# A change to a kernel

A Trainium2 kernel in Tile. Each change is traced through the code before it is run; then its result is given, and at the end why.

## The inputs

From the reference program:

~~~python
D_MODEL = 1024
BATCH = 1
SEQ = 512
DEPTH = 2
GRID_W = 64
CTX_LEN = 256
EPS = 1e-6
N_REC = (DEPTH + 1) // 2
N_ATT = DEPTH // 2
A_HEADS = 4
A_KEY = 128
A_VAL = D_MODEL // (2 * A_HEADS)
A_QK = A_HEADS * A_KEY
A_V = A_HEADS * A_VAL
B_HEADS = 4
B_VAL = D_MODEL // (2 * B_HEADS)
B_KEY = B_VAL // 2
B_QK = B_HEADS * B_KEY
B_V = B_HEADS * B_VAL
B_GATE_RANK = 16
GLA_GATE_NORM = 16.0
LA_CHUNK = 32
REC_WIDTHS = (A_QK, A_QK, A_QK, A_V, A_V, B_QK, B_QK, B_V, B_GATE_RANK, B_GATE_RANK, B_V)
REC_IN = sum(REC_WIDTHS)
REC_OUT = A_V + B_V
C_HEAD_DIM = 64
C_HEADS = D_MODEL // C_HEAD_DIM
C_KV_HEADS = 4
C_Q = C_HEADS * C_HEAD_DIM
C_KV = C_KV_HEADS * C_HEAD_DIM
WINDOW = 128
ATT_BLOCK = 128
ROPE_BASE = 10000.0
FFN_HIDDEN = -(-(8 * D_MODEL) // (3 * 256)) * 256
kernel_name = 'hybrid_hgrn2_gla_swa_dit_block'
_drawn_inputs = setup_inputs
def setup_inputs(seed: int = 0) -> dict:
    key = jax.random.key(seed)
    ks = jax.random.split(key, 19)
    def nrm(k, shape, fan_in, gain=1.0):
        return jax.random.normal(k, shape, jnp.float32) * (gain * fan_in ** -0.5)
    return {
        'x': jax.random.normal(ks[0], (BATCH, SEQ, D_MODEL), jnp.float32),
        'c': jax.random.normal(ks[1], (BATCH, D_MODEL), jnp.float32),
        'ctx': jax.random.normal(ks[2], (BATCH, CTX_LEN, D_MODEL), jnp.float32),
        'c_ctx': jax.random.normal(ks[3], (D_MODEL,), jnp.float32),
        'ada_w': nrm(ks[4], (DEPTH, D_MODEL, 6 * D_MODEL), D_MODEL, 0.5),
        'ada_b': 0.02 * jax.random.normal(ks[5], (DEPTH, 6 * D_MODEL), jnp.float32),
        'norm_g': 1.0 + 0.05 * jax.random.normal(ks[6], (DEPTH, 4, D_MODEL), jnp.float32),
        'rec_w_in': nrm(ks[7], (N_REC, D_MODEL, REC_IN), D_MODEL),
        'rec_w_out': nrm(ks[8], (N_REC, REC_OUT, D_MODEL), REC_OUT),
        'rec_lb_logits': 0.5 * jax.random.normal(ks[9], (N_REC + 1, 2, A_QK), jnp.float32),
        'rec_w_g2': nrm(ks[10], (N_REC, 2, B_GATE_RANK, B_QK), B_GATE_RANK),
        'rec_b_g2': 0.1 * jax.random.normal(ks[11], (N_REC, 2, B_QK), jnp.float32),
        'rec_gn_a': 1.0 + 0.05 * jax.random.normal(ks[12], (N_REC, A_VAL), jnp.float32),
        'rec_gn_b': 1.0 + 0.05 * jax.random.normal(ks[13], (N_REC, B_VAL), jnp.float32),
        'att_w_qkv': nrm(ks[14], (N_ATT, D_MODEL, C_Q + 2 * C_KV), D_MODEL),
        'att_w_o': nrm(ks[15], (N_ATT, C_Q, D_MODEL), C_Q),
        'att_sink': 0.5 * jax.random.normal(ks[16], (N_ATT, C_HEADS), jnp.float32),
        'ffn_w_in': nrm(ks[17], (DEPTH, D_MODEL, 2 * FFN_HIDDEN), D_MODEL),
        'ffn_w_out': nrm(ks[18], (DEPTH, FFN_HIDDEN, D_MODEL), FFN_HIDDEN),
    }
def setup_inputs(seed=0):
    import zlib
    import numpy as np
    out = dict(_drawn_inputs(seed))
    spreads = {}
    factors = {'rec_lb_logits': 6.447,
     'rec_b_g2': 5.602,
     'rec_gn_a': 5.418,
     'rec_gn_b': 5.057,
     'att_sink': 8.0}
    for name, (base, spread) in spreads.items():
        noise = np.random.default_rng([zlib.crc32(name.encode()), seed]).standard_normal(out[name].shape)
        drawn = base * np.exp(spread * noise) if base else spread * noise
        out[name] = __import__('jax').numpy.asarray(drawn.astype(out[name].dtype))
    for name, factor in factors.items():
        out[name] = (out[name] * factor).astype(out[name].dtype)
    return out
~~~

## The kernel

This version passes the check below. Parts that the changes do not touch are left out, as marked.

~~~python
from contextlib import ExitStack
import numpy as np
import concourse.bass as bass
import concourse.tile as tile
from concourse import mybir
from concourse._compat import with_exitstack
from concourse.tile_scheduler_rust import get_on_chip_tiles_read_by_instruction as tiles_read
from concourse.tile_scheduler_rust import get_on_chip_tiles_written_by_instruction as tiles_written
F32 = mybir.dt.float32
F32R = mybir.dt.float32r
U8 = mybir.dt.uint8
AF = mybir.ActivationFunctionType
# ... lines 13 to 15 left out
P = 128
KD = 8
NT_L, NT_C = 512, 256
CH = 64
HID = 22
# ... lines 21 to 37 left out
def block_kernel(ctx, tc, plan, xT, cT, vecs, w2, cst, atm, rope, ada, rec_a, rec_v, rec_g, rec_o, qk_w, v_w, wo_w, ff_in, ff_out, out):
    nc = tc.nc
    mm = nc.tensor.matmul
    base = ctx.enter_context(tc.tile_pool(name="base", bufs=1))
    wp = ctx.enter_context(tc.tile_pool(name="wp", bufs=1))
    up = ctx.enter_context(tc.tile_pool(name="up", bufs=1))
    state = {"pools": [], "n": 0}
    def uid(s):
        state["n"] += 1
        return f"{s}{state['n']}"
# ... lines 48 to 50 left out
    def ut(shape, dt=F32, name="u"):
        return slot(up, "u", shape, dt, name)
    hpool = {}
    def ht(shape, name):
        if hpool.get("n", 0) > 0:
            hpool["n"] -= 1
            return slot(hpool["p"], "h", shape, F32R, name)
        return ut(shape, F32R, name=name)
    NH2 = SLOTS["h"]
    HS = (slice(0, 256), slice(256, 512))
    SPL = 6
    DV, DY = True, False
    WB = 3
    WS = 2
# ... lines 65 to 81 left out
    SL, SC = Stream("l", NT_L), Stream("c", NT_C)
# ... lines 83 to 91 left out
    cfg = {"hi": "p", "lo": "d", "n": 0, "pri": 0, "evp": 150, "ll": False}
    def wload(src, n):
        with ExitStack() as es:
            if cfg["pri"]:
                es.enter_context(tc.high_priority(offset=cfg["pri"]))
            raw = wp.tile([P, 1024], F32, name=uid("raw"), tag="raw", bufs=WB + 1)
            nc.sync.dma_start(out=raw[:, :n], in_=src)
            hi = wp.tile([P, 1024], F32R, name=uid("whi"), tag="whi", bufs=WB)
            lo = wp.tile([P, 1024], F32R, name=uid("wlo"), tag="wlo", bufs=WB)
            q = cfg["n"]
            cfg["n"] += 1
            if cfg["hi"][q % len(cfg["hi"])] == "p":
                nc.gpsimd.tensor_scalar(hi[:, :n], raw[:, :n], 1.0, 0.0, ALU.mult, ALU.add)
            else:
                nc.scalar.copy(hi[:, :n], raw[:, :n])
            (nc.gpsimd if cfg["lo"][q % len(cfg["lo"])] == "p" else nc.vector).tensor_sub(
                lo[:, :n], raw[:, :n], hi[:, :n].bitcast(F32))
        return hi, lo
    def whold(src, n=1024):
        out_ = []
        with ExitStack() as es:
            if cfg["pri"]:
                es.enter_context(tc.high_priority(offset=cfg["pri"]))
            raw = wp.tile([P, 1024], F32, name=uid("raw"), tag="raw", bufs=WB + 1)
            nc.sync.dma_start(out=raw[:, :n], in_=src)
            for i in range(0, n, 512):
                w = min(512, n - i)
                c = slice(i, i + w)
                hi, lo = ht([P, 512], "kwh")[:, :w], ht([P, 512], "kwl")[:, :w]
# ... lines 121 to 126 left out
                (nc.gpsimd if cfg["lo"][q % len(cfg["lo"])] == "p" else nc.vector).tensor_sub(lo, raw[:, c], hi.bitcast(F32))
                out_.append((hi, lo))
        return out_
    def wparts(src, n, key, hold):
        if hold is None:
            return [wload(src, n) + (n // 128,)]
        if key not in hold:
            hold[key] = [(hi, lo, min(4, (n - 512 * i) // 128)) for i, (hi, lo) in enumerate(whold(src, n))]
        return hold[key]
    def gemm_a(ps, wparts, ahi, alo, st, sl=slice(None)):
        acc3(ps, wparts, [(ch(ahi, st, k)[:, sl], ch(alo, st, k)[:, sl]) for k in range(sum(w[2] for w in wparts))])
    def acc3(ps_, wparts, act):
        ws = [(hi[:, j * 128 : (j + 1) * 128], lo[:, j * 128 : (j + 1) * 128]) for hi, lo, nk in wparts for j in range(nk)]
        q = []
        for (wh, wl), (ah, al) in zip(ws, act):
            q += [(wh, ah), (wl, ah)] if cfg["ll"] else [(wh, ah), (wh, al), (wl, ah)]
        if cfg["ll"]:
            q += [(wh, al) for (wh, _), (_, al) in zip(ws, act)]
        for i, (a, b) in enumerate(q):
            mm(ps_, a, b, start=(i == 0), stop=(i == len(q) - 1))
    def gemm_b(ps, whalves, ahi, alo, st, tt):
        t = slice(tt * 128, (tt + 1) * 128)
        kp = KD // len(whalves)
        for k in range(KD):
            hi, lo = whalves[k // kp]
# ... lines 152 to 159 left out
    def ps(tag, shape=(P, 512)):
        c = PC[tag]
        if c in SLOTS:
            return slot(pmm, c, list(shape), F32, "ps_" + tag)
        return pmm.tile(list(shape), F32, name=uid("ps_" + tag), tag=tag, bufs=PB[tag])
# ... lines 165 to 174 left out
    def psg():
        t = rr["tags"][rr["i"] % len(rr["tags"])]
        rr["i"] += 1
        return ps(t)
# ... lines 179 to 183 left out
    def ada_gen(l, parts, dst, hfs=(0, 1)):
# ... lines 185 to 192 left out
        for i, (part, hf) in enumerate(prods):
            for q in range(4):
                for j in range(2):
                    raw = arx[0]()
# ... lines 197 to 209 left out
        for i, (part, hf) in enumerate(prods):
# ... lines 211 to 218 left out
        for hf in [slice(4 * h, 4 * h + 4) for h in hfs]:
# ... lines 220 to 225 left out
    class Acc:
        def __init__(self, st, dve=False):
# ... lines 228 to 233 left out
        def add(self, src, sl, sv=None, own=False):
# ... lines 235 to 257 left out
    def rstd_bc(acc, sl):
        st = acc.st
        n = (sl.stop - sl.start) // P
        with ExitStack() as es:
            if 0:
                es.enter_context(tc.high_priority(offset=0))
            pst = ps("tr")
            for i in range(n):
                t0 = sl.start + i * 128
                src = [t[:, r, t0 : t0 + 128] for t, s_ in zip(acc.t, acc.seen) for r in range(st.r) if (t0, r) in s_]
                src += [t[:, r, t0 - a.start : t0 - a.start + 128] for t, a in acc.extra if a.start <= t0 < a.stop
                        for r in range(t.shape[1])]
                for q, v in enumerate(src):
                    mm(pst[:, i : i + 1], v, ones, start=(q == 0), stop=(q == len(src) - 1))
            sd = sm(4, "sd")
            nc.scalar.activation(sd[:, :n], pst[:, :n], AF.Sqrt, bias=epsc, scale=1.0 / 1024.0)
            rs = sm(4, "rs")
            nc.vector.reciprocal(rs[:, :n], sd[:, :n])
            bc = ps("tr")
            for i in range(n):
                mm(bc[:, i * 128 : (i + 1) * 128], rs[:, i : i + 1].to_broadcast([P, P]), ident, start=True, stop=True)
        return bc[:, : n * P].unsqueeze(1).to_broadcast([P, st.r, n * P])
# ... lines 280 to 282 left out
    def full(st):
        return slice(0, st.nt)
    def sumsq(tiles, st):
        a = Acc(st)
        for t in tiles:
            a.add(t, full(st))
        return a
    def norm_mod(tiles, acc, G, sh, j, u, sl, st=None):
        if acc is not None:
            st = acc.st
            bc = rstd_bc(acc, sl)
            yield
        late = []
        key = uid("nm") if 1 else None
        def low(i, t):
            if acc is None and 0:
                follow(key, nc.vector.tensor_sub(u[1][i][:, :, sl], t, u[0][i][:, :, sl].bitcast(F32)))
                return
            for r in range(st.r):
                k = i * st.r + r
                follow(key, nc.vector.scalar_tensor_tensor(u[1][i][:, r, sl], t[:, r, :], sh[:, j, k : k + 1],
                                                           u[0][i][:, r, sl].bitcast(F32), ALU.add, ALU.subtract))
        for i in range(st.ntile):
            t = ut([P, st.r, st.nt], name="nt")[:, :, sl] if acc is not None else tiles[i][:, :, sl]
            for r in range(st.r):
                k = i * st.r + r
                g_ = G[:, j, k : k + 1]
                if acc is not None:
                    follow(key, nc.vector.scalar_tensor_tensor(t[:, r, :], tiles[i][:, r, sl], g_, bc[:, r, :],
                                                               ALU.mult, ALU.mult))
                elif 0:
                    nc.scalar.activation(t[:, r, :], t[:, r, :], AF.Identity, bias=sh[:, j, k : k + 1], scale=g_)
                    continue
                else:
                    follow(key, nc.vector.tensor_scalar(t[:, r, :], t[:, r, :], g_, None, ALU.mult))
                nc.scalar.activation(u[0][i][:, r, sl], t[:, r, :], AF.Identity, bias=sh[:, j, k : k + 1])
            if acc is None and 0:
                nc.scalar.copy(u[0][i][:, :, sl], t)
            late.append((i, t))
            if len(late) > 1:
                low(*late.pop(0))
            yield
        for v_ in late:
            low(*v_)
        yield
    def residual(tiles, ys, yacc, gg, j, xacc, sl, pat=""):
        st = yacc.st
        bc = rstd_bc(yacc, sl)
        key = uid("res") if 1 else None
        yield
        for i in range(st.ntile):
            y = ys[i][:, :, sl]
            p_ = pat and pat[i] == "p"
            if p_:
                for r in range(st.r):
                    k = i * st.r + r
                    follow(key, nc.vector.scalar_tensor_tensor(y[:, r, :], y[:, r, :], gg[:, j, k : k + 1], bc[:, r, :],
                                                               ALU.mult, ALU.mult))
                follow(key, nc.gpsimd.tensor_add(tiles[i][:, :, sl], tiles[i][:, :, sl], y))
            else:
                follow(key, nc.vector.tensor_mul(y, y, bc))
            for r in range(0 if p_ else st.r):
                k = i * st.r + r
                follow(key, nc.vector.scalar_tensor_tensor(tiles[i][:, r, sl], y[:, r, :], gg[:, j, k : k + 1],
                                                    tiles[i][:, r, sl], ALU.mult, ALU.add))
            if xacc is not None:
                xacc.add(tiles[i][:, :, sl], sl, None, i >= st.ntile - 0)
            yield
    def new_u(st, alloc=None):
        return tuple([(alloc or ut)([P, st.r, st.nt], F32R, name="u" + n_) for _ in range(st.ntile)] for n_ in "hl")
    def evac_y(st, m, p_, ys, yacc, sl):
        with tc.high_priority(offset=cfg["evp"]):
            nc.scalar.copy(ch(ys, st, m)[:, sl], p_)
            yacc.add(p_, sl, m % st.r, m >= KD - 0)
    def new_ys(st, name="y"):
        return [ut([P, st.r, st.nt], name=name) for _ in range(st.ntile)]
    def proj_out(st, src, nparts, a, ys, yacc, ms, sl):
        n = sl.stop - sl.start
        for m in ms:
            parts = []
            for q in range(nparts):
                s_, w = src(m, q)
                hi, lo = wload(s_, w)
                parts.append((hi, lo, w // 128))
            p_ = psg()[:, :n]
            gemm_a(p_, parts, a[0], a[1], st, sl)
            evac_y(st, m, p_, ys, yacc, sl)
# ... lines 370 to 383 stand in the diff
            s = ut([P, st.nt], name="fs")[:, :n]
            with tc.high_priority(offset=cfg["evp"]):
                nc.scalar.activation(s, pg[0], AF.Silu)
                nc.vector.tensor_mul(s, s, pg[1])
# ... lines 388 to 536 stand in the diff
        for m in ms:
            parts = []
            for a in range(0, nk, 8):
                b = min(nk, a + 8)
                parts += wparts(ff_out[l, m, :, (k0 + a) * 128 : (k0 + b) * 128], (b - a) * 128, (m, a),
                                hold if m in keep else None)
            p_ = psg()[:, :n]
            gemm_a(p_, parts, h[0], h[1], SL, sl)
            y = ys[m][:, 0, sl]
            with tc.high_priority(offset=150):
                if first:
                    nc.scalar.copy(y, p_)
                else:
                    nc.vector.tensor_add(y, y, p_)
                if last:
                    yacc.add(y, sl, 0, m >= KD - 0)
            yield
    def ffn_src(l):
        def src(m, q):
            a, b = (0, 1024, 2048, 2816)[q : q + 2]
            return ff_out[l, m, :, a:b], b - a
        return src
    def ffn_out(st, l, h, ys, yacc, ms, sl):
        return proj_out(st, ffn_src(l), 3, h, ys, yacc, ms, sl)
# ... lines 561 to 567 stand in the diff
                pass
    def seq(*gens):
        for g in gens:
            yield from g
    def call(f):
        f()
        yield
    def merge(main, side, ratio):
        acc = 0.0
        for _ in main:
            acc += ratio
            while acc >= 1.0:
                acc -= 1.0
                next(side, None)
            yield
        yield from side
    lbm, lb, oml = (base.tile([P, 8], F32, name=n) for n in ("lbm", "lb", "oml"))
    e0, e1 = base.tile([P, 8], F32, name="lbe0"), base.tile([P, 8], F32, name="lbe1")
    nc.vector.tensor_max(lbm, vec("lb0"), vec("lb1"))
    nc.vector.tensor_sub(e0, vec("lb0"), lbm)
    nc.vector.tensor_sub(e1, vec("lb1"), lbm)
    nc.scalar.activation(e0, e0, AF.Exp)
    nc.scalar.activation(e1, e1, AF.Exp)
    nc.vector.tensor_add(e1, e0, e1)
    nc.vector.reciprocal(e1, e1)
    nc.vector.tensor_mul(lb, e0, e1)
    nc.vector.tensor_scalar(oml, lb, -1.0, 1.0, ALU.mult, ALU.add)
    V0 = ExitStack()
    gp = V0.enter_context(tc.tile_pool(name="gp", bufs=1))
    nx = [NX]
    def xt(shape, dt, name):
        if nx[0] > 0:
            nx[0] -= 1
            return gp.tile(shape, dt, name=uid(name), tag="ux", bufs=NX)
        return ut(shape, dt, name=name)
    FC, FL = full(SC), full(SL)
    ada0 = {}
    G1 = None
    uc = new_u(SC)
    if 0:
        arx[0] = lambda: gp.tile([P, 512], F32, name=uid("ar"), tag="ux", bufs=NX)
    ul = new_u(SL, xt)
    xl0, xl0n = [], []
    def pre_lat():
        xl0.extend(load_x(SL, xT))
        a_ = sumsq(xl0, SL)
        yield
        if 1:
            bc = rstd_bc(a_, FL)
            for i in range(SL.ntile):
                t = ut([P, 1, 512], name="nt")
                nc.vector.tensor_mul(t, xl0[i], bc)
                xl0n.append(t)
                yield
        else:
            xl0n.append(a_)
    XE = 0
    adat[0] = "mm"
# ... lines 626 to 629 left out
    bc0 = rstd_bc(xca, FC)
# ... lines 631 to 635 left out
    if 1:
        drain(ada_gen(0, (1, 0), ada0, (0,)))
        G1 = scale_vec(ada0[1], ng(0, 0), True, None, (0,))
        if XE == 1:
            drain(pre_lat())
        adat[0] = "mm"
        drain(ada_gen(0, (1, 0), ada0, (1,)))
        scale_vec(ada0[1], ng(0, 0), True, G1, (1,))
    else:
        if XE == 1:
            drain(pre_lat())
        drain(ada_gen(0, (1, 0), ada0))
        G1 = scale_vec(ada0[1], ng(0, 0), True)
# ... lines 649 to 655 left out
    drain(norm_mod(xcn, None, G1, ada0[0], 1, uc, FC, st=SC))
# ... lines 657 to 672 left out
    H = (slice(0, 64), slice(64, 128))
# ... lines 674 to 677 left out
    def proj_one(st, idx, u):
        hi, lo = wload(rec_a[idx], 1024)
        p_ = psg()[:, : st.nt]
# ... lines 681 to 700 left out
        for st in (SC, SL):
# ... lines 702 to 741 left out
        for hf in range(2):
# ... lines 743 to 753 left out
        p_ = proj_one(st, 16, u)
        with tc.high_priority(offset=cfg["evp"]):
# ... lines 756 to 828 left out
    def kv_of(kT, v, c):
        kv = ps("kv")
        lo = 64 * (c % 2)
# ... lines 832 to 845 left out
        return gp.tile([P, 4, CH], F32, name=uid("T"), tag="T", bufs=6)
# ... lines 847 to 857 left out
        nc.scalar.activation(ss, ss, AF.Sqrt, bias=epsc, scale=1.0 / 128.0)
# ... lines 859 to 861 left out
    def gla_a(st):
# ... lines 863 to 867 left out
        T = [None] * npair
        ob = [None] * npair
        ss = base.tile([P, npair, 4], F32, name=uid("oss"), tag=f"oss{st.name}", bufs=2)
        for d in (1, 0):
# ... lines 872 to 905 left out
            R = carry.get(("A", d), (None,))[0]
            for tt in range(npair) if d == 0 else range(npair - 1, -1, -1):
# ... lines 908 to 916 left out
                for s in (0, 1) if d == 0 else (1, 0):
# ... lines 918 to 921 left out
                    if not (is_l and c == (n - 1 if d == 0 else 0)):
                        kv3 = kv_of(kT, f.vA, c)
                        R = ut([P, 4, 128], name="R")
# ... lines 925 to 964 left out
    def gla_b_feat(st):
# ... lines 966 to 1005 left out
        f0, f1 = H
# ... lines 1007 to 1018 left out
    def gla_b(st):
# ... lines 1020 to 1023 left out
        f0, f1 = H
# ... lines 1025 to 1048 left out
        for tt in range(npair):
            T = [new_t(), new_t()]
# ... lines 1051 to 1053 left out
            for c in (2 * tt, 2 * tt + 1):
# ... lines 1055 to 1058 left out
                else:
                    s_ = ut([P, 4, 128], name="SBf")
# ... lines 1061 to 1085 left out
    def gate_y(st, g, y):
# ... lines 1087 to 1093 left out
        for tt in range(st.ntok):
# ... lines 1095 to 1100 left out
            for h in range(4):
                hs, ts_ = slice(h * 128, (h + 1) * 128), slice(tt * 128, (tt + 1) * 128)
                yh, yl = ch(y[0], st, g * 4 + h)[:, ts_], ch(y[1], st, g * 4 + h)[:, ts_]
                nc.scalar.copy(yh, tr[:, hs])
                nc.vector.tensor_sub(yl, tr[:, hs], yh.bitcast(F32))
            yield
    def rec_out(st, y, ys, yacc):
        gn = vec("gn")
        for m in range(KD):
            raw = wp.tile([P, 1024], F32, name=uid("raw"), tag="raw", bufs=WB + 1)
            nc.sync.dma_start(out=raw, in_=rec_o[m])
            hi = wp.tile([P, 1024], F32R, name=uid("whi"), tag="whi", bufs=WB)
            lo = wp.tile([P, 1024], F32R, name=uid("wlo"), tag="wlo", bufs=WB)
            for g in range(2):
                s = slice(g * 512, (g + 1) * 512)
                nc.scalar.mul(hi[:, s], raw[:, s], gn[:, g : g + 1])
                nc.vector.scalar_tensor_tensor(lo[:, s], raw[:, s], gn[:, g : g + 1], hi[:, s].bitcast(F32),
                                               ALU.mult, ALU.subtract)
            p_ = psg()[:, : st.nt]
            gemm_a(p_, [(hi, lo, KD)], y[0], y[1], st)
# ... lines 1121 to 1123 left out
    rr["tags"] = ["mm", "mm", "kv", "kv", "kv"]
    def setpri(v):
        cfg["pri"] = v
# ... lines 1127 to 1130 left out
    def late(f):
        yield from f()
    cfg["pri"] = 0
    SH = 0
    zside = iter(())
    if SH:
# ... lines 1137 to 1139 left out
        drain(seq(ga, rec_v_group(SC, 0, uc)))
    else:
        rest = iter(())
        ga = rec_group_a(SC, uc)
        for i in range(6):
            cfg["pri"] = 0 if i < 4 else 0
            next(ga)
        cfg["pri"] = 200
        drain(merge(seq(ga, rec_v_group(SC, 0, uc)), norm_lat0(), 0.7))
    rr["tags"] = ["mm"]
    engines("rb")
    rr["tags"] = ['mm']
    drain(merge(seq(rest, rec_group_b(SC, uc), rec_v_group(SC, 1, uc), rec_group_g(SC, uc)), seq(gla_a(SC), gla_b_feat(SC)), 2.8))
    engines("la")
    adat[0] = 'kv'
    rr["tags"] = ['mm', 'mm', 'kv']
    ycs, yoc, yac = new_u(SC), new_ys(SC), Acc(SC)
    drain(merge(merge(seq(rec_v_group(SL, 0, ul)) if SH else seq(rec_group_a(SL, ul), rec_v_group(SL, 0, ul)), ada_gen(0, (2, 4, 3, 5), ada0), 1.8),
                seq(gla_b(SC), gate_y(SC, 0, ycs), gate_y(SC, 1, ycs), rec_out(SC, ycs, yoc, yac)), 2.0))
    gg1 = scale_vec(ada0[2], ng(0, 1), False)
    G2 = scale_vec(ada0[4], ng(0, 2), True)
    gg2 = scale_vec(ada0[5], ng(0, 3), False)
    uc2 = new_u(SC)
    def ctx_mid():
        nonlocal xc
        xc = load_x(SC, cT)
        xa = Acc(SC, DV)
        yield from residual(xc, yoc, yac, gg1, 1, xa, FC, {'ln1': 'pppppppp', 'lw1': 'dpdpdpdp', 'lw0': 'pdddpddd', 'la0': 'dpdpdpdd', 'la1': 'dpdpdpdd', 'ln0': 'dddpdddp', 'cm': 'pdddpddd', 'lm': 'dddpdddp'}.get("cm", ""))
        yield from norm_mod(xc, xa, G2, ada0[3], 1, uc2, FC)
    ada1 = {}
    side = {"a": lambda: seq(gla_a(SL), gla_b_feat(SL), ctx_mid()),
            "b": lambda: seq(gla_a(SL), ctx_mid(), gla_b_feat(SL)),
            "c": lambda: seq(merge(gla_a(SL), ctx_mid(), 0.3), gla_b_feat(SL)),
            "d": lambda: seq(ctx_mid(), gla_a(SL), gla_b_feat(SL))}["c"]()
    engines("lb")
    rr["tags"] = ['mm']
    main_ = seq(rec_group_b(SL, ul), rec_v_group(SL, 1, ul), rec_group_g(SL, ul))
    if 0 == 0:
        drain(merge(main_, side, 3.6))
    else:
        drain(merge(merge(main_, side, 3.6), ada_gen(1, (0, 1, 2, 3, 4, 5)[:0], ada1), 1.5))
    yls, yol, yal = new_u(SL), new_ys(SL), Acc(SL)
    hc = new_h(SC)
    engines("ci")
    rr["tags"] = ["mm", "mm", "kv"]
    drain(merge(ffn_in(SC, 0, uc2, hc, range(HID), FC), seq(gla_b(SL), gate_y(SL, 0, yls), gate_y(SL, 1, yls)), 0.8))
    engines("ro")
    drain(rec_out(SL, yls, yol, yal))
    V0.close()
# ... lines 1189 to 1203 stand in the diff
    xca = Acc(SC, DV)
    adat[0] = "o"
    GA = 13
    hl0 = new_h(SL, GA)
    side = seq(residual(xc, yc2, ya2, gg2, 1, xca, FC, {'ln1': 'pppppppp', 'lw1': 'dpdpdpdp', 'lw0': 'pdddpddd', 'la0': 'dpdpdpdd', 'la1': 'dpdpdpdd', 'ln0': 'dddpdddp', 'cm': 'pdddpddd', 'lm': 'dddpdddp'}.get("c2", "")), ada_gen(1, tuple([0, 1, 2, 3, 4]), ada1))
# ... lines 1209 to 1218 stand in the diff
    drain(merge(lat_ffn0(), side, 0.7))
    G1 = scale_vec(ada1[1], ng(1, 0), True)
    uc3 = new_u(SC)
    hold_o = {}
    po = lambda ms, sl: out_part(0, hl0, GA, HID - GA, yl2, yla2, ms, sl, False, True, hold_o, [5, 6])
    engines("lo")
    drain(merge(po(range(SPL), FL), norm_mod(xc, xca, G1, ada1[0], 1, uc3, FC), 1.0))
    KVW = {}
    def kv_weights():
        for idx in (8, 9):
            KVW[idx] = whold(qk_w[idx])
            yield
        KVW["v"] = []
        for q in range(2):
            KVW["v"] += whold(v_w[q])
            yield
    engines("kw")
    hpool["n"] = NH2
    kp = 2
    if kp == 0:
        drain(kv_weights(), po(range(SPL, KD), HS[0]))
    elif kp == 1:
        drain(po(range(SPL, KD), HS[0]), kv_weights())
    elif kp == 2:
        drain(merge(po(range(SPL, KD), HS[0]), kv_weights(), 1.5))
    engines("lo2")
    xla = Acc(SL, DV)
    u3 = new_u(SL)
    def lat_next(h):
        yield from residual(xl, yl2, yla2, gg2, 0, xla, HS[h], {'ln1': 'pppppppp', 'lw1': 'dpdpdpdp', 'lw0': 'pdddpddd', 'la0': 'dpdpdpdd', 'la1': 'dpdpdpdd', 'ln0': 'dddpdddp', 'cm': 'pdddpddd', 'lm': 'dddpdddp'}.get("ln%d" % h, ""))
        yield from norm_mod(xl, xla, G1, ada1[0], 0, u3, HS[h])
    if "kv" == "po0":
        drain(ada_gen(1, tuple([]), ada1))
    drain(merge(po(range(SPL, KD), HS[1]), lat_next(0), 6.0))
    if "kv" == "po":
        drain(ada_gen(1, tuple([]), ada1))
# ... lines 1255 to 1262 left out
    def kcols(t, kv, c0, n):
        if c0 < 256:
            return (KCH, KCL)[t][kv // 2][:, kv % 2, c0 : c0 + n]
        return (KLH, KLL)[t][kv][:, c0 - 256 : c0 - 256 + n]
    swap = [i ^ 1 for i in range(32)]
    def k_stack(src, m, c0, n):
        for h in range(2):
            kv = 2 * m + h
            a = src[64 * h : 64 * h + 64, :n]
            own, oth = slice(64 * h, 64 * h + 64), slice(64 - 64 * h, 128 - 64 * h)
            kh, kl = kcols(0, kv, c0, n), kcols(1, kv, c0, n)
            nc.scalar.copy(kh[own], a)
            nc.scalar.copy(kh[oth], a)
# ... lines 1276 to 1286 left out
    def qk_proj(idx, u, st, sl):
        w = [(hi, lo, 4) for hi, lo in KVW[idx]] if idx in KVW else [wload(qk_w[idx], 1024) + (KD,)]
        p_ = psg()[:, : sl.stop - sl.start]
        gemm_a(p_, w, u[0], u[1], st, sl)
        return p_
    def v_proj(st, u, tts, t0):
        for tt in tts:
            p_ = psg()[:, :256]
            gemm_b(p_, KVW["v"], u[0], u[1], st, tt)
            nc.scalar.copy(VT[t0 + tt], p_)
            yield
    def kv_ctx():
        for m in range(2):
            p_ = qk_proj(8 + m, uc3, SC, FC)
            kc = ut([P, 256], name="kc")
            nc.scalar.copy(kc, p_)
            k_stack(kc, m, 0, 256)
            yield
        yield from v_proj(SC, uc3, range(2), 0)
    def kv_lat(h):
        for m in range(2):
            y = roped(qk_proj(8 + m, u3, SL, HS[h]), HS[h])
# ... lines 1309 to 1324 left out
    drain(merge(seq(kv_ctx(), kv_lat(0)) if 1 else seq(kv_lat(0), kv_ctx()), lat_next(1), 2.5))
    adat[0] = "o"
    if "kv" == "kv":
        drain(ada_gen(1, tuple([]), ada1))
# ... lines 1329 to 1336 left out
    def att(b, kv):
# ... lines 1338 to 1350 left out
        nk = 128 * len(ktiles)
        mx = [sm(4, "mx") for _ in banks]
        Ps = []
        for g in range(4):
            q = QS[kv * 4 + g][:, b * 128 : (b + 1) * 128]
            pt_ = ap_.tile([P, 640], F32, name=uid("P"), tag="P", bufs=NP)
            p0 = 0
            for bi, bk in enumerate(banks):
                sc = ps("kv")
                o0 = 0
                for c0, w in bk:
                    mm(sc[:, o0 : o0 + w], q, kcols(0, kv, c0, w), start=True, stop=False)
                    mm(sc[:, o0 : o0 + w], q, kcols(1, kv, c0, w), start=False, stop=True)
                    o0 += w
                nc.vector.tensor_tensor_reduce(pt_[:, p0 : p0 + o0], sc[:, :o0], am[bi], 1.0, -3.0e38,
                                               ALU.add, ALU.max, mx[bi][:, g : g + 1])
                p0 += o0
            Ps.append(pt_)
            yield
        sk = vec("sink", kv * 4, kv * 4 + 4)
# ... lines 1371 to 1375 left out
        nc.vector.tensor_scalar(nm, mx, -1.0, None, ALU.mult)
        for g in range(4):
            nc.scalar.activation(Ps[g][:, :nk], Ps[g][:, :nk], AF.Exp, bias=nm[:, g : g + 1],
# ... lines 1379 to 1384 left out
        for g in range(4):
            e_ = "pppp"[g]
            if e_ == "a":
                nc.scalar.mul(Ps[g][:, :nk], Ps[g][:, :nk], rd[:, g : g + 1])
            else:
                (nc.gpsimd if e_ == "p" else nc.vector).tensor_scalar(Ps[g][:, :nk], Ps[g][:, :nk], rd[:, g : g + 1], 0.0, ALU.mult, ALU.add)
        yield "a"
        o = ps("o")
        for j, kt in enumerate(ktiles):
            tr = ps("tr")
# ... lines 1395 to 1399 left out
            else:
                nc.scalar.copy(t_, tr)
            for i in range(2):
                mm(o[64 * i : 64 * i + 64, :256], VT[kt][:, kv * 64 : kv * 64 + 64], t_[:, 256 * i : 256 * i + 256],
                   start=(j == 0), stop=(j == len(ktiles) - 1))
            yield
        cs = slice((b % 2) * 128, (b % 2) * 128 + 128)
        o3 = o[:, :256].rearrange("p (g t) -> p g t", g=2)
        oh = OT[b // 2][0][kv][:, :, cs]
        nc.scalar.copy(oh, o3)
        nc.vector.tensor_sub(OT[b // 2][1][kv][:, :, cs], o3, oh.bitcast(F32))
        yield
    def piped(units, depth):
        live = []
        for u_ in units:
            g_ = att(*u_)
            for t in g_:
                yield
                if t == "a":
                    break
            live.append(g_)
            if len(live) > depth:
                yield from live.pop(0)
        yield from seq(*live)
    AD = 0
    rr["tags"] = ["mm"]
    if "kv" == "q":
        drain(ada_gen(1, tuple([]), ada1))
    engines("at")
    drain(merge(piped([(b, kv) for kv in (0, 1) for b in (0, 1)], AD), q_lat(range(4, 8)), 0.09))
    drain(piped([(b, kv) for kv in (2, 3) for b in (0, 1)], AD))
    yw, ywa, xla1 = new_ys(SL), Acc(SL, DY), Acc(SL, DV)
    hold_w = {}
    def wo(h):
        for m in range(KD):
            p_ = psg()[:, :256]
# ... lines 1436 to 1448 stand in the diff
    engines("wo")
    drain(merge(wo(1), lat_next2(0), 2.5))
    adat[0] = 'o'
    drain(ada_gen(1, tuple([5]), ada1))
    gg2b = scale_vec(ada1[5], ng(1, 3), False)
    P1.close()
    rr["tags"] = ["mm", "mm", "kv", "kv", "kv"]
    H3 = ctx.enter_context(tc.tile_pool(name="h2b", bufs=1))
    hpool["p"], hpool["n"] = H3, NH2
    GB = 13
    hl1 = new_h(SL, GB)
# ... lines 1460 to 1472 stand in the diff
    pf = lambda ms, sl: out_part(1, hl2, GB, HID - GB, yf, yfa, ms, sl, False, True, hold_p, [])
    engines("fo")
    SPT = 5
    drain(pf(range(SPT), FL), pf(range(SPT, KD), HS[0]))
    def last(h):
        for i, _ in enumerate(residual(xl, yf, yfa, gg2b, 0, None, HS[h], {'ln1': 'pppppppp', 'lw1': 'dpdpdpdp', 'lw0': 'pdddpddd', 'la0': 'dpdpdpdd', 'la1': 'dpdpdpdd', 'ln0': 'dddpdddp', 'cm': 'pdddpddd', 'lm': 'dddpdddp'}.get("la%d" % h, ""))):
            if i > 0:
                nc.sync.dma_start(out=out[:, i - 1, HS[h]], in_=xl[i - 1][:, 0, HS[h]])
            yield
    drain(merge(pf(range(SPT, KD), HS[1]), last(0), 3.0))
    drain(last(1))
_OUT_SHAPE = (P, KD, NT_L)
def _layout(inp):
    f = lambda n: np.ascontiguousarray(np.asarray(inp[n], dtype=np.float32))
    cols = lambda v: v.reshape(-1, P).T
    A = {}
    A["xT"] = f("x")[0].T.reshape(KD, P, NT_L).transpose(1, 0, 2)
    A["cT"] = f("ctx")[0].T.reshape(KD, P, NT_C).transpose(1, 0, 2)
    v = np.zeros((P, VEC_W), np.float32)
    def put(n, a):
        v[:, VEC[n][0] : VEC[n][1]] = a
    put("c", np.stack([cols(f("c")[0]), cols(f("c_ctx"))], axis=2).reshape(P, 16))
    put("adab", np.concatenate([cols(f("ada_b")[l]) for l in range(2)], axis=1))
    put("ng", cols(f("norm_g").reshape(-1)))
    lbl = f("rec_lb_logits")
    put("lb0", cols(lbl[0].reshape(-1)))
    put("lb1", cols(lbl[1].reshape(-1)))
    bg = f("rec_b_g2")[0].reshape(2, 4, 64)
    put("bg2", bg.transpose(0, 2, 1).reshape(P, 4))
    put("gn", np.stack([f("rec_gn_a")[0], f("rec_gn_b")[0]], axis=1))
    put("sink", np.broadcast_to(f("att_sink")[0][None, :], (P, 16)))
    A["vecs"] = v
    w2 = np.zeros((32, 4, 2, 64), np.float32)
    g2 = f("rec_w_g2")[0].reshape(2, 16, 4, 64)
    w2[0:16, :, 0] = g2[0]
# ... lines 1508 to 1519 left out
    L = np.where(kj >= qi, 0.0, -1e30)
    R = np.where(kj <= qi, 0.0, -1e30)
    z = np.zeros((P, P))
    A["atm"] = np.concatenate([z, z, L, z, R, z, z, z, R], axis=1).astype(np.float32)
    t = np.arange(NT_L)
    half = 32
    inv = (10000.0 ** (-np.arange(0, half, 2, dtype=np.float32) / half)).astype(np.float32)
    ang = np.concatenate([(t // 64)[:, None].astype(np.float32) * inv, (t % 64)[:, None].astype(np.float32) * inv], axis=-1)
    cs, sn = np.cos(ang).T, np.sin(ang).T
# ... lines 1529 to 1542 left out
    half_k = lambda s: np.stack([np.stack([kxm(w[q * 512 : (q + 1) * 512, s + hf * 256 : s + hf * 256 + 256])
                                           for q in range(2)]) for hf in range(2)])
# ... lines 1545 to 1551 left out
    wo = f("att_w_o")[0].reshape(4, 2, 2, 64, 1024).transpose(0, 2, 1, 3, 4).reshape(1024, 1024)
    A["wo_w"] = mt(wo)
    fi = f("ffn_w_in")
    A["ff_in"] = np.stack([np.stack([mt(fi[l][:, :2816]), mt(fi[l][:, 2816:])], axis=1) for l in range(2)])
# ... lines 1556 to 1558 left out
_INS = ["xT", "cT", "vecs", "w2", "cst", "atm", "rope", "ada", "rec_a", "rec_v", "rec_g", "rec_o", "qk_w", "v_w",
        "wo_w", "ff_in", "ff_out"]
# ... lines 1561 to 1569 left out
        for i, (name, tiles) in enumerate(uses):
# ... lines 1571 to 1598 left out
def kernel(**inputs):
# ... lines 1600 to 1603 left out
    def program(plan, trace_only=False):
        nc = _bacc.Bacc("TRN2", target_bir_lowering=False, num_devices=1)
        args = [nc.dram_tensor(f"in_{n}_dram", arr[n].shape, mybir.dt.from_np(arr[n].dtype), kind="ExternalInput").ap()
                for n in _INS]
        args.append(nc.dram_tensor("out_0_dram", _OUT_SHAPE, F32, kind="ExternalOutput").ap())
# ... lines 1609 to 1635 left out
~~~

## The check

Each version is built for the chip and then run in the instruction-level simulator with its race detector on. The run must end, and the outputs must be finite and agree with the reference within bounds. A version can fail by a data race, a semaphore race, a deadlock, NaN or inf, wrong values, a read of memory that it has not written, or a refusal by the build. The simulator fills memory that was never written with NaN and refuses most reads of bytes that still belong to an earlier tile. Tile gives a tile its slot at its first write; tiles of one tag take their slots in the order in which the code first writes them, while other ready work may be reordered; a deadlock over slots is found when the kernel is built. The race detector takes semaphore waits and drains, with what follows from them, as order. Queue order serves between TensorE's matmuls and transposes, except in the row-tile case below; on another engine it does not order a compute instruction's write after an earlier compute instruction's read, whatever the distance. It also counts as data races, when nothing orders them, two engines on one PSUM bank and 32-partition quadrant, reads included; two matmuls from different row tiles of one tiling mode into one bank and quadrant; and two Pool instructions in which different Q7 cores both read or both write the same 16 partitions, the cores being counted from each operand's start partition. A wait on an engine's compute instruction covers its earlier compute instructions. Most reads of SBUF or PSUM bytes last written under another tensor's name are refused, padding included.

## Change 1, to the kernel above

~~~diff
--- before.py
+++ after.py
@@ -370,14 +370,14 @@
             yield
     def new_h(st, n=HID):
         return tuple([ht([P, st.r, st.nt], name="h" + n_) for _ in range(n // st.r)] for n_ in "hl")
-    def ffn_in(st, l, u, h, ms, sl, m0=0):
+    def ffn_in(st, l, u, h, ms, sl, m0=0, hold=None, keep=()):
         n = sl.stop - sl.start
         for m in ms:
             pg = []
             for q in range(2):
-                hi, lo = wload(ff_in[l, m, q], 1024)
+                w = wparts(ff_in[l, m, q], 1024, (m, q), hold if (m, q) in keep else None)
                 p_ = psg()[:, :n]
-                gemm_a(p_, [(hi, lo, KD)], u[0], u[1], st, sl)
+                gemm_a(p_, w, u[0], u[1], st, sl)
                 pg.append(p_)
                 if q == 0:
                     yield
@@ -388,149 +388,6 @@
             hh = ch(h[0], st, m - m0)[:, sl]
             nc.scalar.copy(hh, s)
             nc.vector.tensor_sub(ch(h[1], st, m - m0)[:, sl], s, hh.bitcast(F32))
-            yield
-    SCH = (("s2", "11", 0, 0), ("s5", "22", 0, 1), ("A22", "c", 1, 0), ("A11", "b", 1, 1), ("s1", "a", 3, 0), ("s7", "e", 2, 0),
-           ("s6", "d", 2, 1))
-    def split(src, w):
-        hi = wp.tile([P, 1024], F32R, name=uid("whi"), tag="whi", bufs=WB)
-        lo = wp.tile([P, 1024], F32R, name=uid("wlo"), tag="wlo", bufs=WB)
-        if 'a' == "a":
-            nc.scalar.copy(hi[:, :w], src)
-        else:
-            nc.gpsimd.tensor_scalar(hi[:, :w], src, 1.0, 0.0, ALU.mult, ALU.add)
-        nc.vector.tensor_sub(lo[:, :w], src, hi[:, :w].bitcast(F32))
-        return hi, lo
-    def str_weights(src1, src2, w):
-        with tc.high_priority(offset=200):
-            raw = []
-            for s_ in (src1, src2):
-                r = wp.tile([P, 1024], F32, name=uid("raw"), tag="raw", bufs=WB + 1)
-                nc.sync.dma_start(out=r[:, : 2 * w], in_=s_)
-                raw.append(r)
-            g, u_ = raw
-            L, R, B = slice(0, w), slice(w, 2 * w), slice(0, 2 * w)
-            ws = hpool["p"].tile([P, 1024], F32, name=uid("ws"), tag="ws", bufs=WS)
-            e = {"p": nc.gpsimd, "d": nc.vector}
-            en = [e[c] for c in "pppdp"]
-            en[0].tensor_sub(ws[:, R], u_[:, L], g[:, L])
-            en[1].tensor_add(u_[:, L], u_[:, L], u_[:, R])
-            en[2].tensor_add(ws[:, L], g[:, L], g[:, R])
-            W = {}
-            def put(hl, *names):
-                for i, n_ in enumerate(names):
-                    W[n_] = tuple(t[:, i * w : (i + 1) * w] for t in hl)
-            put(split(u_[:, B], 2 * w), "s2", "A22")
-            put(split(ws[:, B], 2 * w), "s5", "s6")
-            en[3].tensor_sub(g[:, R], g[:, R], u_[:, R])
-            put(split(g[:, B], 2 * w), "A11", "s7")
-            en[4].tensor_add(g[:, L], g[:, L], u_[:, R])
-            put(split(g[:, L], w), "s1")
-        return W
-    def str_unit(W, B, nk):
-        T = [None] * 4
-        o = ut([P, 2, 256], name="so")
-        x = ut([P, 2, 256], name="sx")
-        y = ut([P, 2, 256], name="sy")
-        for w, b, t, c in SCH:
-            if T[t] is None:
-                T[t] = ps("mm" if t == 3 else "kv").rearrange("p (c n) -> p c n", c=2)
-            acc3(T[t][:, c, :], [W[w] + (nk,)], B[b])
-            yield
-            with tc.high_priority(offset=cfg["evp"]):
-                if w == "s5":
-                    nc.scalar.copy(y, T[0])
-                elif w == "A11":
-                    nc.vector.tensor_add(o, T[1], y)
-                    for i in range(2):
-                        nc.vector.tensor_sub(x[:, i, :], T[1][:, i, :], y[:, 1 - i, :])
-                elif w == "s1":
-                    m1 = ut([P, 256], name="m1")
-                    nc.scalar.copy(m1, T[3][:, 0, :])
-                elif w == "s6":
-                    nc.vector.tensor_add(y, T[2], m1.unsqueeze(1).to_broadcast([P, 2, 256]))
-        (nc.gpsimd if "p" == "p" else nc.vector).tensor_add(y, y, x)
-        return o, y
-    def ffn_in_s(l, U, h, ms, m0=0):
-        for m in ms:
-            W = str_weights(ff_in[l, m, 0], ff_in[l, m, 1], 512)
-            o, y = yield from str_unit(W, U, 4)
-            nc.scalar.activation(o[:, 1, :], o[:, 1, :], AF.Silu)
-            nc.scalar.activation(y[:, 0, :], y[:, 0, :], AF.Silu)
-            f = ut([P, 2, 256], name="fs")
-            for i in range(2):
-                (nc.gpsimd if "pp"[i] == "p" else nc.vector).tensor_mul(f[:, i, :], y[:, i, :], o[:, i, :])
-            hh = h[0][m - m0]
-            f = f.rearrange("p c n -> p (c n)").unsqueeze(1)
-            nc.scalar.copy(hh, f)
-            nc.vector.tensor_sub(h[1][m - m0], f, hh.bitcast(F32))
-            yield
-    def str_operand(tiles, xacc, G, sh, j, U, conv):
-        F = [[None] * 4, [None] * 4]
-        def hl(c, i, src):
-            hi, lo = (ht([P, 2, 256], name="U" + n_) for n_ in "hl")
-            nc.scalar.copy(hi, src)
-            nc.vector.tensor_sub(lo, src, hi.bitcast(F32))
-            for r in range(2):
-                U[c][2 * i + r] = (hi[:, r, :], lo[:, r, :])
-        def comb(c, i, a, b, sub, eng):
-            t = ut([P, 2, 256], name="Us")
-            (eng.tensor_sub if sub else eng.tensor_add)(t, a, b)
-            hl(c, i, t)
-        def half(hf):
-            sl = HS[hf]
-            bc = rstd_bc(xacc, sl)
-            yield
-            for i in (0, 2, 1, 3):
-                t = F[hf][i] = ut([P, 2, 256], name="F")
-                for r in range(2):
-                    k = 2 * i + r
-                    nc.vector.scalar_tensor_tensor(t[:, r, :], tiles[k][:, 0, sl], G[:, j, k : k + 1], bc[:, 0, :],
-                                                   ALU.mult, ALU.mult)
-                    ts_ = 'a'
-                    if ts_ == "a":
-                        nc.scalar.activation(t[:, r, :], t[:, r, :], AF.Identity, bias=sh[:, j, k : k + 1])
-                    else:
-                        nc.vector.tensor_scalar(t[:, r, :], t[:, r, :], sh[:, j, k : k + 1], None, ALU.add)
-                c = f"{i // 2 + 1}{hf + 1}"
-                if c in ("11", "22") or conv:
-                    hl(c, i % 2, t)
-                yield
-                if hf == 0 and i > 1:
-                    comb("c", i - 2, F[0][i], F[0][i - 2], True, nc.gpsimd)
-                    yield
-            if hf == 0:
-                return
-            cn = 'pddp'
-            e = {"p": nc.gpsimd, "d": nc.vector}
-            for i in range(2):
-                (b11, b21), (b12, b22) = ((F[h_][i], F[h_][i + 2]) for h_ in range(2))
-                for q, (c, x, y, sub) in enumerate((("b", b12, b22, True), ("a", b11, b22, False), ("e", b21, b22, False),
-                                                    ("d", b11, b12, False))):
-                    comb(c, i, x, y, sub, e[cn[q]])
-                    yield
-        return half
-    def new_U():
-        return {c: [None] * 4 for c in ("11", "12", "21", "22", "a", "b", "c", "d", "e")}
-    def conv_u(U, hf):
-        return [U[f"1{hf + 1}"][k] for k in range(4)] + [U[f"2{hf + 1}"][k] for k in range(4)]
-    def gemm_c(ps_, parts, uc_):
-        acc3(ps_, parts, uc_)
-    def ffn_in_c(l, U, h, ms, hf, hold, keep):
-        sl = HS[hf]
-        for m in ms:
-            pg = []
-            for q in range(2):
-                p_ = psg()[:, :256]
-                gemm_c(p_, wparts(ff_in[l, m, q], 1024, (m, q), hold if (m, q) in keep else None), conv_u(U, hf))
-                pg.append(p_)
-                yield
-            s_ = ut([P, 256], name="fs")
-            with tc.high_priority(offset=cfg["evp"]):
-                nc.scalar.activation(s_, pg[0], AF.Silu)
-                nc.vector.tensor_mul(s_, s_, pg[1])
-            hh = h[0][m][:, 0, sl]
-            nc.scalar.copy(hh, s_)
-            nc.vector.tensor_sub(h[1][m][:, 0, sl], s_, hh.bitcast(F32))
             yield
     def out_part(l, h, k0, nk, ys, yacc, ms, sl, first, last, hold=None, keep=()):
         n = sl.stop - sl.start
@@ -561,7 +418,7 @@
     def engines(ph):
         cfg["pri"] = {}.get(ph, 200)
         cfg["ll"] = ph in []
-        cfg["hi"], cfg["lo"] = {'co': ['a', 'ddp'], 'rb': ['p', 'ddp'], 'ci': ['a', 'd'], 'kv': ['a', 'ddp'], 'wo': ['pa', 'd'], 'l0': ['pa', 'd'], 'lo2': ['p', 'dp'], 'kw': ['a', 'd']}.get(ph, ("p", "d"))
+        cfg["hi"], cfg["lo"] = {'co': ['a', 'ddp'], 'rb': ['p', 'ddp'], 'ci': ['a', 'd'], 'kv': ['a', 'ddp'], 'wo': ['pa', 'd'], 'l0': ['a', 'd'], 'f1': ['a', 'd'], 'lo2': ['p', 'dp'], 'kw': ['a', 'd']}.get(ph, ("p", "d"))
     def drain(*gens):
         for g in gens:
             for _ in g:
@@ -1189,15 +1046,14 @@
     H2 = ExitStack()
     hpool["p"], hpool["n"] = H2.enter_context(tc.tile_pool(name="h2", bufs=1)), NH2
     yc2, ya2 = new_ys(SC), Acc(SC)
-    U2 = new_U()
+    u2 = new_u(SL)
     xl = None
     xla = Acc(SL, DV)
     def lat_mid():
         nonlocal xl
         xl = load_x(SL, xT)
         yield from residual(xl, yol, yal, gg1, 0, xla, FL, {'ln1': 'pppppppp', 'lw1': 'dpdpdpdp', 'lw0': 'pdddpddd', 'la0': 'dpdpdpdd', 'la1': 'dpdpdpdd', 'ln0': 'dddpdddp', 'cm': 'pdddpddd', 'lm': 'dddpdddp'}.get("lm", ""))
-        half = str_operand(xl, xla, G2, ada0[3], 0, U2, False)
-        yield from seq(half(0), half(1))
+        yield from norm_mod(xl, xla, G2, ada0[3], 0, u2, FL)
     engines("co")
     drain(merge(ffn_out(SC, 0, hc, yc2, ya2, range(KD), FC), lat_mid(), 3.8))
     rr["tags"] = ["mm", "mm", "kv", "kv", "kv"]
@@ -1209,10 +1065,10 @@
     yl2, yla2 = new_ys(SL), Acc(SL, DY)
     def lat_ffn0():
         nonlocal hl0
-        yield from ffn_in_s(0, U2, hl0, range(GA))
+        yield from ffn_in(SL, 0, u2, hl0, range(GA), FL)
         yield from out_part(0, hl0, 0, GA, yl2, yla2, range(KD), FL, True, False)
         hl0 = new_h(SL, HID - GA)
-        yield from ffn_in_s(0, U2, hl0, range(GA, HID), GA)
+        yield from ffn_in(SL, 0, u2, hl0, range(GA, HID), FL, GA)
         if 7 & 1:
             preload_sqrt()
     engines("l0")
@@ -1436,13 +1292,12 @@
             gemm_a(p_, wparts(wo_w[m], 1024, m, hold_w if m in [0, 1] else None), OT[h][0], OT[h][1], SC)
             evac_y(SL, m, p_, yw, ywa, HS[h])
             yield
-    U4 = new_U()
+    u4 = new_u(SL)
     gg1 = scale_vec(ada1[2], ng(1, 1), False)
     G2 = scale_vec(ada1[4], ng(1, 2), True)
-    half4 = str_operand(xl, xla1, G2, ada1[3], 0, U4, True)
     def lat_next2(h):
         yield from residual(xl, yw, ywa, gg1, 0, xla1, HS[h], {'ln1': 'pppppppp', 'lw1': 'dpdpdpdp', 'lw0': 'pdddpddd', 'la0': 'dpdpdpdd', 'la1': 'dpdpdpdd', 'ln0': 'dddpdddp', 'cm': 'pdddpddd', 'lm': 'dddpdddp'}.get("lw%d" % h, ""))
-        yield from half4(h)
+        yield from norm_mod(xl, xla1, G2, ada1[3], 0, u4, HS[h])
     drain(merge(piped([(b, kv) for kv in range(4) for b in (2, 3)], AD), wo(0), 0.09))
     if 7 & 4:
         preload_sqrt()
@@ -1460,13 +1315,13 @@
     N0 = 5
     engines("f1")
     hold_f = {}
-    kf = [tuple(v) for v in [[0, 0], [0, 1]]]
-    drain(merge(seq(ffn_in_c(1, U4, hl1, range(N0), 0, hold_f, kf), ffn_in_c(1, U4, hl1, range(N0), 1, hold_f, kf)),
-                lat_next2(1), 1.1))
+    kf = [(m, q) for m in range(2) for q in range(2)]
+    drain(merge(seq(ffn_in(SL, 1, u4, hl1, range(N0), HS[0], 0, hold_f, kf),
+                    ffn_in(SL, 1, u4, hl1, range(N0), HS[1], 0, hold_f, kf)), lat_next2(1), 1.1))
     yf, yfa = new_ys(SL), Acc(SL, DY)
-    drain(ffn_in_s(1, U4, hl1, range(N0, GB)), out_part(1, hl1, 0, GB, yf, yfa, range(KD), FL, True, False))
+    drain(ffn_in(SL, 1, u4, hl1, range(N0, GB), FL), out_part(1, hl1, 0, GB, yf, yfa, range(KD), FL, True, False))
     hl2 = new_h(SL, HID - GB)
-    drain(ffn_in_s(1, U4, hl2, range(GB, HID), GB))
+    drain(ffn_in(SL, 1, u4, hl2, range(GB, HID), FL, GB))
     if 7 & 2:
         preload_sqrt()
     hold_p = {}
~~~

### Trace

Step 1, the hunks in order.
- (a) `ffn_in` gains `hold=None, keep=()`. Weights come through `wparts`, so held pairs are taken through `ht` (an "h" slot while `hpool["n"]` is above 0, else a "u" slot) instead of the `whi`/`wlo` tags.
- (b) The Strassen-like helpers (`str_weights`, `str_unit`, `ffn_in_s`, `str_operand`, `new_U`, `ffn_in_c`) go, and with them the tag "ws" in `hpool["p"]`.
- (c) `engines` gets `'l0': ['a','d']` and a new `'f1': ['a','d']`.
- (d) `u2 = new_u(SL)` replaces `U2`: 16 F32R tiles in "u" slots. `lat_mid` ends with `norm_mod` over `FL`.
- (e) `lat_ffn0` calls `ffn_in` twice.
- (f) `u4 = new_u(SL)` replaces `U4`. `lat_next2(h)` ends with `norm_mod(..., u4, HS[h])`.
- (g) `kf` becomes four pairs. Two `ffn_in` calls, over HS[0] and HS[1], are merged with `lat_next2(1)` at ratio 1.1. Later calls use `FL`.

Step 2, hunk (a). Is the weight list still well formed? With `hold is None`, `wparts` returns `[wload(src, 1024) + (8,)]`, a triple (hi, lo, 8), and `acc3` slices eight 128-column blocks from it. `gemm_a` sums `w[2]` to 8 and pairs k = 0..7. With a hold, `whold` cuts 1024 columns into two pieces, giving (hi, lo, 4) twice: 4 + 4 = 8 again. The positional call `ffn_in(SL, 1, u4, hl1, range(N0), HS[0], 0, hold_f, kf)` lands on st, l, u, h, ms, sl, m0, hold, keep. Shapes and arguments agree.

Step 3, hunk (b). Does any remaining printed line call a removed name? `wo`, `lat_mid`, `lat_next2` and the f1 block all have their calls replaced. The printed lines hold no other use, and no hand-written wait went with the block.

Step 4, hunk (c). `'a'` selects `nc.scalar.copy(hi, raw)` from SBUF to SBUF and `'d'` selects a VectorE subtract. Phase 'ci' already runs this pair, and both operands are plain SBUF, so both forms are legal.

Step 5, hunk (d). Is `u2` complete before its reader? `drain(merge(ffn_out(...), lat_mid(), 3.8))` ends with `yield from side`, so all of `lat_mid` is traced before `lat_ffn0`. `norm_mod` over `FL` writes `u[0][i][:, r, sl]` and, through `low`, `u[1][i]` for i = 0..7, and the `for v_ in late` loop flushes the last one. Every column of `u2` is written before `ffn_in` reads it.

Whether 16 more "u" tiles fit rests on `SLOTS`, `slot` and the plan, which are left out. In exchange the 28 tiles that `U2` took through `ht` and the "ws" tiles are gone, so no total can be formed.

Step 6, hunk (e). For m = 13, `ch(h[0], st, m - m0)` gives index 0 of the new `hl0` of 9 tiles; for m = 21 it gives index 8. In the first call m = 0..12 with 13 tiles. Indices stay in range.

Step 7, hunk (f), first half. `drain(merge(wo(1), lat_next2(0), 2.5))` finishes `lat_next2(0)`. That writes `u4[0][i][:, 0, 0:256]` and `u4[1][i][:, 0, 0:256]` for all eight i. Columns 256:512 of `u4` stay unwritten at this point, since only `lat_next2(1)` writes them.

Step 8, hunk (g). Does `ffn_in` over HS[1] come after `lat_next2(1)` in the code's order? The merge interleaves them, so the yields have to be counted.

Main, over HS[0]: `ffn_in` yields once at `if q == 0:` and once after the final `tensor_sub`. No other yield lies between, so there are two per m. `N0 = 5` is unchanged, so HS[0] gives 10 yields and the 11th `next` starts HS[1].

Side, `lat_next2(1)`: `residual` yields once after `bc`, then once for each of the 8 tiles: 9 steps. `norm_mod` yields once after `rstd_bc` (10th), once per tile for i = 0..7 (11th to 18th), and once after the flush (19th). `low(0)` comes only in the 12th step.

Merge: `acc += 1.1` per main yield.
- First trip: 1 side step.
- Middle trip, after 5 main yields: 5 steps, still inside `residual`.
- After 10 main yields: 1.1 × 10 = 11, so 10 or 11 side steps by rounding.

So when main resumes for the 11th time, at most i = 0 of `norm_mod` has had its high part written, and no low part at all has been written in columns 256:512.

Step 9, the read at that 11th resume. `ffn_in` with m = 0 and sl = slice(256, 512) runs `gemm_a(p_, w, u[0], u[1], st, sl)`. That builds `ch(ahi, st, k)[:, 256:512]` and `ch(alo, st, k)[:, 256:512]` for k = 0..7, and `acc3` issues the matmuls. The high parts of k = 1..7 and every low part are read with no write before them in the code.

Could Tile hold these matmuls back until the later writes? It derives its dependencies from the order in which accesses are recorded. A write recorded after a read becomes a write-after-read, so the ScalarE and VectorE writes are made to wait for the matmuls. The order is therefore fixed the wrong way round on every schedule.

Step 10, did the older code escape this? `ffn_in_c` yielded after q = 0, after q = 1 and at the end: 3 per m, 15 for HS[0], which puts the side at 16 steps. Its reader, `conv_u(U, 1)`, needed "12" and "22", complete by step 14 (9 + 1 + 4). The old spacing covered the need. The new one has 10 yields against a need of 19 steps, or 18 without the last low part.

Step 11, what the read finds. The `u4` tiles got their "u" slots at the HS[0] writes. Columns 256:512 of those slots hold bytes last written under earlier tiles' names, or were never written. The simulator refuses the first kind. "u" slots turn over through the whole kernel, so the refusal is what to expect.

Step 12, the rest of (g). The held pairs take 16 tiles through `ht` instead of 8, while `U4`'s tiles no longer go through `ht`. `ffn_in` over `FL` for m = 5..12 runs after the merge has drained, when `u4` is complete.

Step 13, weighing. The left-out slot plan could refuse or deadlock at build time, but nothing printed shows it. The fault of steps 8 and 9 is certain on every schedule: TensorE reads the second half of `u4` before `norm_mod` writes it. The forecast is a refused read of bytes that were not written under that tile.

Verdict before the run: it reads memory that it has not written, or goes out of bounds (chance of passing: 4 in 100).

### Result

The version read memory that it had not written, or went out of bounds.

~~~text
RuntimeError: Attempt to read data for sbuf tensor ul2344_12563 (id: 1885) accessed memory that's potentially conflicting with
  - pT2556_13432 (line 50, id: 2011)
~~~

## Trying a fix

Steps 8, 9 and 11 found this fault. `ul2344_12563` (id 1885) is likely a low tile of `u4`, and `pT2556_13432` (id 2011) the earlier owner of its bytes. The second `ffn_in` must be traced only after `lat_next2(1)` ends; the drain sets that without a yield count.

~~~diff
--- before.py
+++ after.py
@@ -1317,6 +1317,6 @@
     hold_f = {}
     kf = [(m, q) for m in range(2) for q in range(2)]
-    drain(merge(seq(ffn_in(SL, 1, u4, hl1, range(N0), HS[0], 0, hold_f, kf),
-                    ffn_in(SL, 1, u4, hl1, range(N0), HS[1], 0, hold_f, kf)), lat_next2(1), 1.1))
+    drain(merge(ffn_in(SL, 1, u4, hl1, range(N0), HS[0], 0, hold_f, kf), lat_next2(1), 1.1),
+          ffn_in(SL, 1, u4, hl1, range(N0), HS[1], 0, hold_f, kf))
     yf, yfa = new_ys(SL), Acc(SL, DY)
     drain(ffn_in(SL, 1, u4, hl1, range(N0, GB), FL), out_part(1, hl1, 0, GB, yf, yfa, range(KD), FL, True, False))
~~~

`merge` ends with `yield from side`, so all 19 steps of `lat_next2(1)`, the last low part included, are recorded before `ffn_in` over HS[1] starts; its matmuls then wait for those writes. The held pairs stay in `hold_f` and serve both halves. The new order changes lifetimes in "u" and "h" slots, whose plan is left out, so a refusal or deadlock there remains possible. The failing version did build, which makes that unlikely. Chance of passing: 89 in 100.

The patched version passed the check.

The run confirms the cause: with the HS[1] pass drained after the merge, the refused read is gone (not run on a chip). The patch cures the fault and keeps all of the change but the place of the HS[1] pass inside the merge. It gives up the interleaving, in the code, of the last 8 or 9 steps of `lat_next2(1)` with the HS[1] pass. The printed lines show no second place to mend.

## Why change 1 failed

The deciding rule is in the check: most reads of bytes last written under another tensor's name are refused, and this one was. Before the change, the three yields per m of `ffn_in_c` protected these lines: 16 side steps came before the second half was read, and its operand needed 14. The change moved both numbers: `ffn_in` gives at most 11 side steps there, and `norm_mod` makes its last write in the 19th, so the old 16 would not have been enough either.

A chip would be harmed: Tile records the later writes as write-after-read, so the matmuls would take stale bytes (not run).

The trace in hindsight. Steps 7 to 9 decided it, and they hold. A detail is false: step 3 lists `wo` among the places whose calls are replaced, but its calls are unchanged; a place it misses is `lat_ffn0`, whose `ffn_in_s` calls are replaced. Its conclusion stands. Recounted, the numbers of step 10 hold, as do step 5's 28 tiles (14 `hl` calls, two each) and step 12's 16 against 8. Step 11's expected refusal is confirmed by the message. Step 5's space doubt rested on left-out lines; the failing version got as far as a run, so space did not stop its build, and the patched version passed as well. The rounding left open in step 8 (10 or 11) is likely 11, since a `ul` name is reported.

To carry over. When either generator of a `merge`, or its ratio, is changed, recount the side steps that come before each read of what the side writes, and compare them with the step that makes the last write which that read needs.
